# Scheduling of the deferred adaptive-modulation reductions against the branch-output matmuls

A Trainium2 kernel in Tile, reviewed for correctness before it was run.

## The reference

~~~python
import math
import jax, jax.numpy as jnp
from jax import lax
import numpy as np
D_MODEL = 1024
BATCH = 1
SEQ = 1024
DEPTH = 1
CHUNK = 64
D_CONV_A = D_MODEL
KERNEL_A = 31
D_INNER = 2 * D_MODEL
HEAD_DIM_SSM = 64
N_HEADS_SSM = D_INNER // HEAD_DIM_SSM
N_GROUPS = 4
D_STATE = 128
KERNEL_SSM = 4
D_XBC = D_INNER + 2 * N_GROUPS * D_STATE
D_IN_PROJ = 2 * D_CONV_A + D_INNER + D_XBC + N_HEADS_SSM
D_FF = 2816
KERNEL_FFN = 3
N_BRANCH = 2
N_MOD = 6
EPS = 1e-6
EPS_SSM_NORM = 1e-5
kernel_name = "hybrid_conformer_ssd_convffn_block"
def rmsnorm(x, g, eps=EPS):
    xf = x.astype(jnp.float32)
    y = xf * lax.rsqrt(jnp.mean(xf * xf, axis=-1, keepdims=True) + eps)
    return (y * g.astype(jnp.float32)).astype(x.dtype)
def layernorm(x, g, b, eps=EPS):
    xf = x.astype(jnp.float32)
    mu = jnp.mean(xf, axis=-1, keepdims=True)
    var = jnp.mean(jnp.square(xf - mu), axis=-1, keepdims=True)
    y = (xf - mu) * lax.rsqrt(var + eps)
    return (y * g.astype(jnp.float32) + b.astype(jnp.float32)).astype(x.dtype)
def causal_dwconv(x, w, b):
    k = w.shape[0]
    y = lax.conv_general_dilated(
        x, w[:, None, :].astype(x.dtype), window_strides=(1,), padding=[(k - 1, 0)],
        dimension_numbers=("NWC", "WIO", "NWC"), feature_group_count=x.shape[-1])
    return y + b
def modulate(h, shift, scale):
    return h * (1.0 + scale[:, None, :]) + shift[:, None, :]
def ssd_scan(xh, dt, a, bm, cm):
    bsz, seqlen, n_heads, hdim = xh.shape
    nc = seqlen // CHUNK
    hg = n_heads // N_GROUPS
    x = xh.astype(jnp.float32).reshape(bsz, nc, CHUNK, N_GROUPS, hg, hdim)
    dtc = dt.reshape(bsz, nc, CHUNK, N_GROUPS, hg)
    bc = bm.astype(jnp.float32).reshape(bsz, nc, CHUNK, N_GROUPS, D_STATE)
    cc = cm.astype(jnp.float32).reshape(bsz, nc, CHUNK, N_GROUPS, D_STATE)
    da = dtc * a.reshape(N_GROUPS, hg)
    acum = jnp.cumsum(da, axis=2)
    xdt = x * dtc[..., None]
    seg = acum[:, :, :, None] - acum[:, :, None, :]
    causal = jnp.tril(jnp.ones((CHUNK, CHUNK), dtype=bool))[None, None, :, :, None, None]
    decay = jnp.exp(jnp.where(causal, seg, -jnp.inf))
    cb = jnp.einsum("bclgn,bcsgn->bclsg", cc, bc)
    y_diag = jnp.einsum("bclsg,bclsgh,bcsghp->bclghp", cb, decay, xdt)
    decay_to_end = jnp.exp(acum[:, :, -1:] - acum)
    states = jnp.einsum("bclgn,bclgh,bclghp->bcghpn", bc, decay_to_end, xdt)
    chunk_decay = jnp.exp(acum[:, :, -1])
    def step(carry, inp):
        st, dec = inp
        new = carry * dec[..., None, None] + st
        return new, carry
    init = jnp.zeros((bsz, N_GROUPS, hg, hdim, D_STATE), jnp.float32)
    _, prev = lax.scan(step, init, (jnp.swapaxes(states, 0, 1), jnp.swapaxes(chunk_decay, 0, 1)))
    prev = jnp.swapaxes(prev, 0, 1)
    y_off = jnp.einsum("bclgn,bcghpn,bclgh->bclghp", cc, prev, jnp.exp(acum))
    return (y_diag + y_off).reshape(bsz, seqlen, n_heads, hdim)
def setup_inputs(seed: int = 0) -> dict:
    key = jax.random.key(seed)
    ks = jax.random.split(key, 32)
    def nrm(k, shape, scale):
        return jax.random.normal(k, shape, jnp.float32) * scale
    L = DEPTH
    dt_u = jax.random.uniform(ks[13], (L, N_HEADS_SSM), jnp.float32)
    dt0 = jnp.exp(dt_u * (math.log(0.1) - math.log(0.001)) + math.log(0.001))
    dt_bias = dt0 + jnp.log(-jnp.expm1(-dt0))
    return {
        "x": nrm(ks[0], (BATCH, SEQ, D_MODEL), 1.0),
        "c": nrm(ks[1], (BATCH, D_MODEL), 1.0),
        "w_ada": nrm(ks[2], (L, D_MODEL, N_MOD * D_MODEL), 0.5 * D_MODEL ** -0.5),
        "b_ada": nrm(ks[3], (L, N_MOD * D_MODEL), 0.02),
        "norm1_g": 1.0 + nrm(ks[4], (L, D_MODEL), 0.02),
        "w_in": nrm(ks[5], (L, D_MODEL, D_IN_PROJ), D_MODEL ** -0.5),
        "conv_a_w": nrm(ks[6], (L, KERNEL_A, D_CONV_A), KERNEL_A ** -0.5),
        "conv_a_b": nrm(ks[7], (L, D_CONV_A), 0.02),
        "ln_a_g": 1.0 + nrm(ks[8], (L, D_CONV_A), 0.02),
        "ln_a_b": nrm(ks[9], (L, D_CONV_A), 0.02),
        "w_a_out": nrm(ks[10], (L, D_CONV_A, D_MODEL), D_CONV_A ** -0.5),
        "b_a_out": nrm(ks[11], (L, D_MODEL), 0.02),
        "conv_ssm_w": nrm(ks[12], (L, KERNEL_SSM, D_XBC), KERNEL_SSM ** -0.5),
        "conv_ssm_b": nrm(ks[14], (L, D_XBC), 0.02),
        "dt_bias": dt_bias,
        "a_log": jnp.log(jax.random.uniform(ks[15], (L, N_HEADS_SSM), jnp.float32, 1.0, 16.0)),
        "d_skip": 1.0 + nrm(ks[16], (L, N_HEADS_SSM), 0.1),
        "ssm_norm_g": 1.0 + nrm(ks[17], (L, D_INNER), 0.02),
        "w_b_out": nrm(ks[18], (L, D_INNER, D_MODEL), D_INNER ** -0.5),
        "w_gate": nrm(ks[19], (L, D_MODEL, N_BRANCH * D_MODEL), D_MODEL ** -0.5),
        "b_gate": nrm(ks[20], (L, N_BRANCH * D_MODEL), 0.02),
        "w_o": nrm(ks[21], (L, D_MODEL, D_MODEL), D_MODEL ** -0.5),
        "norm2_g": 1.0 + nrm(ks[22], (L, D_MODEL), 0.02),
        "w_up": nrm(ks[23], (L, D_MODEL, 2 * D_FF), D_MODEL ** -0.5),
        "conv_ffn_w": nrm(ks[24], (L, KERNEL_FFN, 2 * D_FF), KERNEL_FFN ** -0.5),
        "conv_ffn_b": nrm(ks[25], (L, 2 * D_FF), 0.02),
        "w_down": nrm(ks[26], (L, D_FF, D_MODEL), D_FF ** -0.5),
        "norm_f_g": 1.0 + nrm(ks[27], (D_MODEL,), 0.02),
    }
def reference(x, c, w_ada, b_ada, norm1_g, w_in, conv_a_w, conv_a_b, ln_a_g, ln_a_b,
              w_a_out, b_a_out, conv_ssm_w, conv_ssm_b, dt_bias, a_log, d_skip,
              ssm_norm_g, w_b_out, w_gate, b_gate, w_o, norm2_g, w_up, conv_ffn_w,
              conv_ffn_b, w_down, norm_f_g):
    bsz, seqlen, _ = x.shape
    for i in range(DEPTH):
        mod = jax.nn.silu(c) @ w_ada[i] + b_ada[i]
        sh1, sc1, gt1, sh2, sc2, gt2 = jnp.split(mod, N_MOD, axis=-1)
        h = modulate(rmsnorm(x, norm1_g[i]), sh1, sc1)
        proj = h @ w_in[i]
        a_val, a_gate, z, xbc, dt_raw = jnp.split(
            proj, np.cumsum([D_CONV_A, D_CONV_A, D_INNER, D_XBC]).tolist(), axis=-1)
        u = a_val * jax.nn.sigmoid(a_gate)
        u = causal_dwconv(u, conv_a_w[i], conv_a_b[i])
        u = jax.nn.silu(layernorm(u, ln_a_g[i], ln_a_b[i]))
        out_a = u @ w_a_out[i] + b_a_out[i]
        xbc = jax.nn.silu(causal_dwconv(xbc, conv_ssm_w[i], conv_ssm_b[i]))
        xs, bm, cm = jnp.split(xbc, [D_INNER, D_INNER + N_GROUPS * D_STATE], axis=-1)
        xs_h = xs.reshape(bsz, seqlen, N_HEADS_SSM, HEAD_DIM_SSM)
        dt = jax.nn.softplus(dt_raw.astype(jnp.float32) + dt_bias[i].astype(jnp.float32))
        a = -jnp.exp(a_log[i].astype(jnp.float32))
        y = ssd_scan(xs_h, dt,  a,
                     bm.reshape(bsz, seqlen, N_GROUPS, D_STATE),
                     cm.reshape(bsz, seqlen, N_GROUPS, D_STATE))
        y = y + xs_h.astype(jnp.float32) * d_skip[i].astype(jnp.float32)[:, None]
        y = y.reshape(bsz, seqlen, D_INNER) * jax.nn.silu(z.astype(jnp.float32))
        yg = y.reshape(bsz, seqlen, N_GROUPS, D_INNER // N_GROUPS)
        yg = yg * lax.rsqrt(jnp.mean(yg * yg, axis=-1, keepdims=True) + EPS_SSM_NORM)
        y = (yg.reshape(bsz, seqlen, D_INNER) * ssm_norm_g[i].astype(jnp.float32)).astype(x.dtype)
        out_b = y @ w_b_out[i]
        g_a, g_b = jnp.split(jax.nn.sigmoid(h @ w_gate[i] + b_gate[i]), N_BRANCH, axis=-1)
        mix = (g_a * out_a + g_b * out_b) @ w_o[i]
        x = x + gt1[:, None, :] * mix
        h2 = modulate(rmsnorm(x, norm2_g[i]), sh2, sc2)
        up = causal_dwconv(h2 @ w_up[i], conv_ffn_w[i], conv_ffn_b[i])
        f_gate, f_val = jnp.split(up, 2, axis=-1)
        x = x + gt2[:, None, :] * ((jax.nn.silu(f_gate) * f_val) @ w_down[i])
    return rmsnorm(x, norm_f_g)
_first_inputs = setup_inputs
def setup_inputs(seed=0):
    import zlib
    import numpy as np
    out = dict(_first_inputs(seed))
    spreads = {}
    factors = {'norm1_g': 8.0,
     'conv_a_b': 8.0,
     'ln_a_g': 8.0,
     'ln_a_b': 8.0,
     'b_a_out': 8.0,
     'conv_ssm_b': 8.0,
     'd_skip': 5.162,
     'ssm_norm_g': 8.0,
     'b_gate': 8.0,
     'norm2_g': 8.0,
     'conv_ffn_b': 8.0,
     'norm_f_g': 3.118}
    for name, (base, spread) in spreads.items():
        noise = np.random.default_rng([zlib.crc32(name.encode()), seed]).standard_normal(out[name].shape)
        drawn = base * np.exp(spread * noise) if base else spread * noise
        out[name] = __import__('jax').numpy.asarray(drawn.astype(out[name].dtype))
    for name, factor in factors.items():
        out[name] = (out[name] * factor).astype(out[name].dtype)
    return out
_narrow_inputs = setup_inputs
def setup_inputs(seed=0):
    out = dict(_narrow_inputs(seed))
    wider = {'ln_a_g': 4.69,
     'ln_a_b': 4.47,
     'b_a_out': 3.19,
     'd_skip': 12.0,
     'ssm_norm_g': 3.09,
     'norm_f_g': 3.55}
    for name, times in wider.items():
        mean = out[name].mean()
        out[name] = (mean + times * (out[name] - mean)).astype(out[name].dtype)
    return out
_drawn_inputs = setup_inputs
def setup_inputs(seed=0):
    import zlib
    import numpy as np
    out = dict(_drawn_inputs(seed))
    spreads = {}
    factors = {'d_skip': 32.697}
    for name, (base, spread) in spreads.items():
        noise = np.random.default_rng([zlib.crc32(name.encode()), seed]).standard_normal(out[name].shape)
        drawn = base * np.exp(spread * noise) if base else spread * noise
        out[name] = __import__('jax').numpy.asarray(drawn.astype(out[name].dtype))
    for name, factor in factors.items():
        out[name] = (out[name] * factor).astype(out[name].dtype)
    return out
~~~

## The kernel before

This version passed the check below.

Parts that the change does not touch are left out, as marked.

~~~python
from contextlib import ExitStack
import concourse.bass as bass
import concourse.tile as tile
from concourse import mybir
from concourse._compat import with_exitstack
F32 = mybir.dt.float32
F32R = mybir.dt.float32r
AF = mybir.ActivationFunctionType
ALU = mybir.AluOpType
AX = mybir.AxisListType
PSUM = bass.MemoryType.PSUM
DRAM = bass.MemoryType.DRAM
P = 128
D = 1024
T = 1024
HT = 512
KD = D // P
NMOD = 6
NH = 32
NG = 4
HG = NH // NG
HD = 64
CL = 128
NC = T // CL
DFF = 2816
NF = DFF // P
KA = 31
KS = 4
KF = 3
KH = KD // 2
EPS = 1e-6
EPS_SSM = 1e-5
FILL = ("ppgp", "pgpgg", "pgpgg", "pggg")
ORDER = ("fafbfspfppfpafbsfppzpzpzz",) * 3 + ("fafbspfppfpabfsppzpzpzz",)
_COLS = [
# ... lines 36 to 41 left out
_OFF = {}
# ... lines 43 to 46 left out
NPAR = _n
@with_exitstack
def block_kernel(ctx: ExitStack, tc: tile.TileContext, x, xT, par, cst, dtp, w_ada, w_in, w_dt,
                 w_gate, w_a_out, w_b_out, w_o, w_up, w_down, w_dn, out):
    nc = tc.nc
    V, S, G, PE = nc.vector, nc.scalar, nc.gpsimd, nc.tensor
    cpool = ctx.enter_context(tc.tile_pool(name="cpool", bufs=1))
    hpool = ctx.enter_context(tc.tile_pool(name="hpool", bufs=16))
    wpool = ctx.enter_context(tc.tile_pool(name="wpool", bufs=3))
    tpool = ctx.enter_context(tc.tile_pool(name="tpool", bufs=2))
    small = ctx.enter_context(tc.tile_pool(name="small", bufs=2))
    dram = ctx.enter_context(tc.tile_pool(name="dram", bufs=1, space=DRAM))
    pctx, env = ExitStack(), {}
    def psum_pools(nd):
        pctx.close()
        for k, b in (("psd", nd), ("pss", 8 - 2 * nd)):
            env[k] = pctx.enter_context(tc.tile_pool(name=f"{k}{nd}", bufs=b, space=PSUM, reuse_waits="tile"))
    ctx.callback(pctx.close)
    psum_pools(2)
    def pair_psum():
        pctx.close()
        env["pss"] = None
        for i in (1, 2):
            env["pd", i] = pctx.enter_context(tc.tile_pool(name=f"pd{i}", bufs=2, space=PSUM, reuse_waits="tile"))
    def pair_ps(i, name):
        return env["pd", i].tile([P, T], F32, tag=f"pd{i}", name=name)
    def dense_ps(name):
        return env["psd"].tile([P, T], F32, tag="d", name=name)
    def small_ps(name):
        if env["pss"] is None:
            return pair_ps(2, name)[:, 0:HT]
        return env["pss"].tile([P, HT], F32, tag="s", name=name)
    def big_tmp(name):
        return tpool.tile([P, T], F32, tag="big", name=name)
    def h_tile(name, dtype=F32R):
        return hpool.tile([P, T], dtype, tag="h", name=name)
# ... lines 83 to 95 left out
    pars = cpool.tile([P, NPAR], F32, name="pars")
    csts = cpool.tile([P, 3 * P], F32, name="csts")
    neghalf = cpool.tile([P, 8], F32, name="neghalf")
# ... lines 99 to 106 left out
    def rstd_a(ps, scale, eps, name):
        n = ps.shape[-1] // P
        junk = small.tile([P, 4, P], F32, tag="junk", name=f"{name}_junk")[:, 0:n]
        mul(junk, ps.rearrange("p (a b) -> p a b", a=n), idb[:, 0:n])
        ms = small.tile([P, 4], F32, tag="ms", name=f"{name}_ms")[:, 0:n]
        V.tensor_reduce(ms, junk, AX.X, ALU.add)
        V.tensor_scalar(ms, ms, scale, eps, ALU.mult, ALU.add)
        rs = small.tile([P, 4], F32, tag="rs", name=f"{name}_rs")[:, 0:n]
        env["pow"] = G.tensor_tensor(rs, ms, neghalf[:, 0:n], ALU.pow)
        dg = small.tile([P, 4, P], F32, tag="junk", name=f"{name}_dg")[:, 0:n]
        mul(dg, idb[:, 0:n], rs.unsqueeze(2).broadcast_to([P, n, P]))
        return dg
    def rstd_b(dg, name):
        dg = dg.rearrange("p a b -> p (a b)")
        ps = small_ps(f"{name}_row")[:, 0:dg.shape[-1]]
        PE.matmul(ps, ones, dg, start=True, stop=True)
        return ps
    def col_sum(sqs, name):
        ps = small_ps(f"{name}_sum")[:, 0:sqs[0].shape[-1]]
        for i, q in enumerate(sqs):
            PE.matmul(ps, ones, q, start=i == 0, stop=i == len(sqs) - 1)
        return ps
    jobs = []
    fetched = {}
    def w_tile(name):
        return wpool.tile([P, 1024], F32R, tag=name.split("_")[0], name=name)
    def job(fn, ap=None, tag=None, make=w_tile):
        jobs.append((fn, ap, tag, make))
    def raw_load(ap, tag):
        raw = wpool.tile([P, 1024], F32, tag="raw", name=f"raw_{tag}", bufs=2)
# ... lines 137 to 139 left out
    def fetch(i, raw=None, tag=None):
        make = w_tile
        if raw is None:
            ap, tag, make = jobs[i][1:]
            raw = raw_load(ap, tag)
        whi, wlo = (make(f"{n}_{tag}")[:, 0:raw.shape[-1]] for n in ("whi", "wlo"))
        split(raw, whi, wlo)
        fetched[i] = (whi, wlo)
    def fetch_ahead(i, n=3):
        for k in range(i, len(jobs)):
            if jobs[k][1] is None:
                continue
            if k not in fetched:
                fetch(k)
            n -= 1
            if n == 0:
                break
    def run_jobs(i0=0):
        for i in range(i0, len(jobs)):
            fn, ap = jobs[i][:2]
            if ap is None:
                fn()
            else:
                fetch_ahead(i)
                fn(fetched.pop(i))
    def dense(outs, w, xs, w0=0, stride=P, after={}):
        whi, wlo = w
        nk = len(xs)
        for k in range(nk):
            a, b = xs[k]
            lh = whi[:, w0 + k * stride:w0 + k * stride + P]
            ll = wlo[:, w0 + k * stride:w0 + k * stride + P]
            for ps, sl in outs:
                PE.matmul(ps, lh, a[:, sl], start=k == 0, stop=False)
                PE.matmul(ps, lh, b[:, sl], start=False, stop=False)
            for ps, sl in outs:
                PE.matmul(ps, ll, a[:, sl], start=False, stop=k == nk - 1)
            if k in after:
                after[k]()
    def dense2(ps, w, xs, **kw):
        dense([(ps[:, hsl(q)], hsl(q)) for q in range(2)], w, xs, **kw)
    mod = cpool.tile([P, NMOD * KD], F32, name="mod")
    sc = cpool.tile([P, KD], F32, name="sc")
    th = cpool.tile([P, KD], F32, name="th")
    S.activation(th, col("c", 0, KD), AF.Tanh, scale=0.5)
    stt(sc, th, 1.0, col("c", 0, KD), ALU.add, ALU.mult)
    V.tensor_scalar(sc, sc, 0.5, None, ALU.mult)
    def halve(name, i, n):
        V.tensor_scalar(col(name, i, n), col(name, i, n), 0.5, None, ALU.mult)
    def ada_step(acc, raw, k):
        if k == 0:
            V.tensor_scalar(acc, raw, sc[:, 0:1], None, ALU.mult)
        else:
            stt(acc, raw, sc[:, k:k + 1], acc, ALU.mult, ALU.add)
    def ada_end(q, acc):
        for hh in range(2):
            ps = small_ps(f"ada_ps{q}_{hh}")
            for j in range(4):
                PE.transpose(ps[:, j * P:(j + 1) * P], acc[:, (4 * hh + j) * P:(4 * hh + j + 1) * P], ident)
            m = mod[:, q * KD + 4 * hh:q * KD + 4 * hh + 4]
            V.tensor_reduce(m, ps.rearrange("p (a b) -> p a b", a=4), AX.X, ALU.add)
            add(m, m, col("b_ada", q * KD + 4 * hh, 4))
    def row_sum(ps, col_k, raw, k):
        kp = 32 * (k % 4)
        PE.matmul(ps[kp:kp + 32], col_k.broadcast_to([P, 32]), raw, start=k < 4, stop=k >= 4)
    def rows_to_cols(ps, dst, rows):
        n = dst.shape[-1]
        S.copy(rows, ps)
        pt = small_ps("rows_t")[:, 0:n * P]
        for j in range(n):
            PE.transpose(pt[:, j * P:(j + 1) * P], rows[:, j * P:(j + 1) * P], ident)
        V.tensor_reduce(dst, pt.rearrange("p (a k r) -> p a k r", a=n, k=4)[:, :, :, 0], AX.X, ALU.add)
    def ada_rows(ps, q, k):
# ... lines 213 to 222 left out
    def pool(name, bufs, c=sctx):
        return c.enter_context(tc.tile_pool(name=name, bufs=bufs, reuse_waits="tile"))
    xp, bcp, cvp, s1 = pool("xp", 6), pool("bcp", 2), pool("cvp", 4), pool("s1", 1)
    ip = pool("ip", 1, ictx)
    wdts = ip.tile([P, KD, NH], F32, name="wdts")
    nc.sync.dma_start(wdts, w_dt)
    hf32 = ip.tile([P, KD, T], F32, name="hf32")
    cst2 = ip.tile([P, 3 * P], F32, name="cst2")
    dtps = ip.tile([P, 2, NH], F32, name="dtps")
    xtok, raws = [], {}
    def any_tile(i, name):
        return xp.tile([P, T], F32, tag="x", name=name) if i < 6 else cvp.tile([P, T], F32, tag="cv", name=name)
    for i in range(KD):
        xtok.append(any_tile(i, f"xtok{i}"))
        nc.sync.dma_start(xtok[i], x[i])
    first_gates = (14, 15)
    raw_g = []
    for q in (1, 0):
# ... lines 241 to 243 left out
        if q:
            for m in first_gates:
                raw_g.append(bcp.tile([P, T], F32, tag="bc", name=f"raw_ga{m}"))
# ... lines 247 to 249 left out
    ssq = cpool.tile([P, KD], F32, name="ssq")
    rs1 = cpool.tile([P, KD], F32, name="rs1")
    for i in range(KD):
# ... lines 253 to 256 left out
        for kk in range(2):
            ps = small_ps(f"xt_ps{i}_{kk}")
            for k in range(4):
                c0 = (4 * kk + k) * P
                PE.transpose(ps[:, k * P:(k + 1) * P], xtok[i][:, c0:c0 + P], ident)
            dst, src = hf32[:, 4 * kk:4 * kk + 4, i * P:(i + 1) * P], ps.rearrange("p (a b) -> p a b", a=4)
            if kk:
# ... lines 264 to 271 left out
    A1 = cpool.tile([P, KD], F32, name="A1")
    stt(A1, mod[:, KD:2 * KD], 1.0, col("norm1_g", 0, KD), ALU.add, ALU.mult)
    halve("b_gate", 0, 16)
    for k in range(KD):
# ... lines 276 to 280 left out
        stt(lo, f, sa, hi.bitcast(F32), ALU.mult, ALU.subtract)
        hs.append((hi, lo))
    gb = cpool.tile([P, 2], F32, name="gb")
    gps = []
    def shift_sum(ks):
        if not gps:
            gps.append([small_ps(f"ada_ps0_{h}") for h in range(2)])
        for k in ks:
            ada_rows(gps[0], 0, k)
    def shift_end():
        ada_rows_end(gps.pop(), 0)
    def bias_sum():
        ps = small_ps("gb_ps")[:, 0:2 * P]
        for i in range(2):
            for k in range(KD):
                row_sum(ps[:, i * P:(i + 1) * P], mod[:, k:k + 1], raw_g[i][:, k * P:(k + 1) * P], k)
        gps.append(ps)
    def bias_end():
        rows_to_cols(gps.pop(), gb, ip.tile([P, 2 * P], F32, name="gb_rows"))
        stt(gb, gb, 0.5, col("b_gate", first_gates[0], 2), ALU.mult, ALU.add)
    def first_gates_job():
        ps = [dense_ps(f"g_ps{m}") for m in first_gates]
        ws = [fetched.pop(("g", i)) for i in range(2)]
        dense2(ps[0], ws[0], hs, after={5: lambda: shift_sum(range(4)), 7: lambda: shift_sum(range(4, KD))})
        dense2(ps[1], ws[1], hs, after={0: shift_end, 2: bias_sum, 4: bias_end})
# ... lines 306 to 316 left out
    yd = dram.tile([16, P, T], F32, name="yd")
    gd = dram.tile([16, P, T], F32, name="gd")
    cud = dram.tile([KD, P, T], F32, name="cud")
    job(first_gates_job)
    dt, acum, mid, cd, dte = (s1.tile([P, NC, NH], F32, name=n) for n in ("dt", "acum", "mid", "cd", "dte"))
    acd = dram.tile([NH, T], F32, name="acd")
    cums, lower, upper = (cst2[:, i * P:(i + 1) * P] for i in range(3))
    dts = {}
    def dt_product():
        dt_ps = dense_ps("dt_ps")
        for k in range(KD):
            kp = 32 * (k % 4)
            for h in range(2):
                PE.matmul(dt_ps[kp:kp + NH, hsl(h)], wdts[:, k], hf32[:, k, hsl(h)], start=k < 4, stop=k >= 4)
        S.copy(hf32[:, 0], dt_ps)
    def dt_softplus():
        psx = [small_ps(f"dt_tok{i}") for i in range(2)]
        for c in range(NC):
            PE.transpose(psx[c // 4][:, (c % 4) * P:(c % 4 + 1) * P], hf32[:, 0, c * CL:(c + 1) * CL], ident)
        xv, ev, zv, wv, qv = (hf32[:, 1 + n // 4, 256 * (n % 4):256 * (n % 4) + 256].rearrange(
            "p (c h) -> p c h", c=NC) for n in range(5))
# ... lines 338 to 353 left out
        stt(dt, qv, 2.0, xv, ALU.mult, ALU.add)
        dts["da"] = ev
        stt(ev, dt, -1.0, ea.unsqueeze(1).broadcast_to([P, NC, NH]), ALU.mult, ALU.mult)
    def dt_sums():
        daf = dts["da"].rearrange("p c h -> p (c h)")
        psa, psb = small_ps("acum_ps"), small_ps("tot_ps")
        PE.matmul(psa[:, 0:256], cums, daf, start=True, stop=True)
        PE.matmul(psa[:, 256:512], lower, daf, start=True, stop=True)
        PE.matmul(psb[:, 0:256], upper, daf, start=True, stop=True)
        PE.matmul(psb[:, 256:512], ones, daf, start=True, stop=True)
        ch = lambda q, i: q[:, 256 * i:256 * i + 256].rearrange("p (c h) -> p c h", c=NC)
        S.copy(acum, ch(psa, 0))
        S.copy(mid, ch(psa, 1))
        S.activation(cd, ch(psb, 1), AF.Exp)
        sub(dte, ch(psb, 0), acum)
        S.activation(dte, dte, AF.Exp)
    def dt_rows():
        acT = hf32[0:NH, 3]
        for hf in range(2):
            pst = small_ps(f"acT{hf}")
            for c in range(4):
                PE.transpose(pst[0:NH, c * CL:(c + 1) * CL], acum[:, 4 * hf + c, :], ident)
            S.copy(acT[:, hsl(hf)], pst[0:NH, :])
            nc.sync.dma_start(acd[:, hsl(hf)], acT[:, hsl(hf)])
        ictx.close()
        env["sp"] = pool("sp", 1)
    acb = {}
    acb_seq = [(hf, HG * g + q) for g in range(NG) for hf in range(2) for q in range(HG)]
    def acb_get(i):
        for k in range(i, min(i + 3, len(acb_seq))):
            if k not in acb:
                hf, h = acb_seq[k]
                acb[k] = env["sp"].tile([P, HT], F32, tag="acb", name=f"acb{hf}_{h}", bufs=4)
                nc.sync.dma_start(acb[k], acd[h:h + 1, hsl(hf)].broadcast_to([P, HT]))
        return acb[i]
    bg = []
    def bg_run(n):
        for _ in range(min(n, len(bg))):
            bg.pop(0)[1]()
    def bg_drain(i):
        while bg and bg[0][0] <= i:
            bg.pop(0)[1]()
    def xbc_job(t, mk):
        def fn(w):
            dst = mk()
            ps = dense_ps(f"xbc_ps{t}")
            dense2(ps, w, hs)
            wc = lambda i: col("conv_ssm_w", t * KS + i)
            S.activation(dst, ps, AF.Identity, scale=wc(KS - 1), bias=col("conv_ssm_b", t))
            for j in range(1, KS):
                stt(dst[:, j:], ps[:, :T - j], wc(KS - 1 - j), dst[:, j:], ALU.mult, ALU.add)
            S.activation(dst, dst, AF.Silu)
            bg_run(6)
        job(fn, w_in[32 + t], f"in{32 + t}")
    def pair_jobs(i):
        st = {}
        def gate(w):
            ps = dense_ps(f"ag_ps{i}")
            dense2(ps, w, hs)
            st["t"] = big_tmp(f"ag_t{i}")
            S.activation(st["t"], ps, AF.Tanh, scale=0.5)
            bg_run(4)
        def val(w):
            ps = dense_ps(f"av_ps{i}")
            dense2(ps, w, hs)
            bg_drain(i - 2)
            u = cvp.tile([P, T], F32, tag="cv", name=f"u{i}")
            stt(u, st["t"], 1.0, ps, ALU.add, ALU.mult)
            cu = cvp.tile([P, T], F32, tag="cv", name=f"cu{i}")
            wc = lambda n: col("conv_a_w", i * KA + n)
            bg.append((i, lambda: S.activation(cu, u, AF.Identity, scale=wc(KA - 1), bias=col("conv_a_b", i))))
            for j in range(1, KA):
                bg.append((i, lambda j=j: stt(cu[:, j:], u[:, :T - j], wc(KA - 1 - j), cu[:, j:],
                                              ALU.mult, ALU.add)))
            bg.append((i, lambda: nc.sync.dma_start(cud[i], cu)))
            bg_run(4)
        job(gate, w_in[8 + i], f"in{8 + i}")
        job(val, w_in[i], f"in{i}")
    def gate_job(m):
        def fn(w):
# ... lines 434 to 437 left out
            nc.scalar.dma_start(gd[m], tt)
            bg_run(4)
        job(fn, w_gate[m], f"ga{m}")
    def e5(name):
        return env["sp"].tile([P, 4, P], F32, tag="e5", name=name, bufs=4)
    hd = lambda q: q.rearrange("p (h d) -> p h d", h=HG)
    def ssd_pieces(g, st):
# ... lines 445 to 447 left out
        def prep(hf):
            b = st["b"]
            btok = env["sp"].tile([P, 4, P], F32, tag="btok", name=f"btok{g}_{hf}")
            psb = small_ps(f"btok_ps{g}_{hf}")
            for i in range(4):
                cc = 4 * hf + i
                PE.transpose(psb[:, i * P:(i + 1) * P], b[:, cc * CL:(cc + 1) * CL], ident)
            S.copy(btok, psb.rearrange("p (a b) -> p a b", a=4))
            psc = small_ps(f"cb_ps{g}_{hf}")
            for i in range(4):
                sl = slice((4 * hf + i) * CL, (4 * hf + i + 1) * CL)
                PE.matmul(psc[:, i * P:(i + 1) * P], b[:, sl], st["c"][:, sl], start=True, stop=True)
            cur["cbm"] = cbm = env["sp"].tile([P, 4, P], F32, tag="cbm", name=f"cbm{g}_{hf}")
            mul(cbm, psc.rearrange("p (a b) -> p a b", a=4), tri.unsqueeze(1).broadcast_to([P, 4, P]))
            cur["xdt"] = env["sp"].tile([P, 4, 512], F32, tag="xdt", name=f"xdt{g}_{hf}")
            cur["prev"] = prev = env["sp"].tile([P, 4, 512], F32, tag="prev", name=f"prev{g}_{hf}")
# ... lines 464 to 466 left out
        def tokens(hf, ii):
            xs, xdt = st["xs"], cur["xdt"]
            for i in ii:
                cc = 4 * hf + i
                pst = small_ps(f"xtok_ps{g}_{cc}")
                for j in range(4):
                    PE.transpose(pst[:, j * P:(j + 1) * P], xs[j][:, cc * CL:(cc + 1) * CL], ident)
                mul(hd(xdt[:, i]), hd(pst), dt[:, cc, hr].unsqueeze(2).broadcast_to([P, HG, HD]))
                if cc < NC - 1:
                    cur["xdd", i] = xdd = e5(f"xdd{g}_{cc}").rearrange("p a b -> p (a b)")
                    mul(hd(xdd), hd(xdt[:, i]), dte[:, cc, hr].unsqueeze(2).broadcast_to([P, HG, HD]))
        def states(hf):
            prev = cur["prev"]
            for i in range(4):
                cc = 4 * hf + i
                if cc == NC - 1:
                    continue
                xdd = cur.pop(("xdd", i))
                pst = small_ps(f"st_ps{g}_{cc}")
                PE.matmul(pst, cur["btok"][:, i], xdd, start=True, stop=True)
                if i < 3:
                    nxt = prev[:, i + 1]
                else:
                    cur["carry"] = nxt = env["sp"].tile([P, 512], F32, tag="carry", name=f"carry{g}")
# ... lines 491 to 495 left out
        def pair(hf, j):
            xdt, prev, cbm = cur["xdt"], cur["prev"], cur["cbm"]
            E = e5(f"E{g}_{hf}_{j}").rearrange("p a b -> p (a b)")
            psy = small_ps(f"yd_ps{g}_{hf}_{j}")
            decs = []
            for e in range(2):
# ... lines 502 to 511 left out
                mul(dec, dec, cbm)
                decs.append(dec)
            for i in range(4):
                for e in range(2):
                    PE.matmul(psy[e * HD:(e + 1) * HD, i * CL:(i + 1) * CL],
                              xdt[:, i, (2 * j + e) * HD:(2 * j + e + 1) * HD], decs[e][:, i],
                              start=True, stop=True)
# ... lines 519 to 522 left out
            for i in range(i0, 4):
                cc = 4 * hf + i
                PE.matmul(pso[:, i * CL:(i + 1) * CL], prev[:, i, j * P:(j + 1) * P],
                          st["c"][:, cc * CL:(cc + 1) * CL], start=True, stop=True)
            mul(E[:, i0 * CL:], E[:, i0 * CL:], pso[:, i0 * CL:])
            ysl = slice(hf * HT + i0 * CL, (hf + 1) * HT)
            add(yt[:, ysl], yt[:, ysl], E[:, i0 * CL:])
        for hf in range(2):
            pieces.append(lambda hf=hf: (prep(hf), tokens(hf, (0, 1))))
            pieces.append(lambda hf=hf: tokens(hf, (2, 3)))
            pieces.append(lambda hf=hf: states(hf))
            for j in range(4):
                pieces.append(lambda hf=hf, j=j: pair(hf, j))
        return pieces
    def z_jobs(g, st):
        def mk(j):
            m = 16 + 4 * g + j
            def fn(w):
# ... lines 541 to 546 left out
                if j == 0:
                    st["sq"] = env["sp"].tile([P, T], F32, tag="ysq", name=f"ysq{g}")
                    S.activation(st["sq"], yt, AF.Square)
                else:
                    q = big_tmp(f"ysq{g}_{j}")
                    S.activation(q, yt, AF.Square)
                    add(st["sq"], st["sq"], q)
                bg_run(4)
            job(fn, w_in[m], f"in{m}")
        for j in range(4):
# ... lines 557 to 571 left out
    for g in range(NG):
        st = {"xs": [None] * 4}
        def mk_x(st, g, j):
            def fn():
                st["xs"][j] = xp.tile([P, T], F32, tag="x", name=f"xs{g}_{j}")
                return st["xs"][j]
            return fn
        def mk_bc(st, g, n):
            def fn():
                st[n] = bcp.tile([P, T], F32, tag="bc", name=f"{n}{g}")
                return st[n]
            return fn
        for t, mk in [(16 + g, mk_bc(st, g, "b")), (20 + g, mk_bc(st, g, "c"))] + [
                (4 * g + j, mk_x(st, g, j)) for j in range(4)]:
            xbc_job(t, mk)
            if late:
                job(late.pop(0))
        pieces = ssd_pieces(g, st)
        n0 = len(jobs)
        for f in FILL[g]:
            if f == "p":
                pair_jobs(pairs.pop(0))
            else:
                gate_job(gates.pop(0))
        n1 = len(jobs)
        late = z_jobs(g, st)
        fill, zs = jobs[n0:n1], jobs[n1:]
        del jobs[n0:]
        for o in ORDER[g]:
            if o == "f":
                jobs.append(fill.pop(0))
            elif o == "z":
                jobs.append(zs.pop(0))
            else:
                job(pieces.pop(0))
        assert not (fill or zs or pieces)
    job(lambda: bg_run(len(bg)))
    while gates:
        gate_job(gates.pop(0))
        if late:
            job(late.pop(0))
    while late:
        job(late.pop(0))
    job(lambda: merge_pools())
    job(lambda: y_raw(0))
    def merge_pools():
        sctx.close()
        env["xp2"] = xctx.enter_context(tc.tile_pool(name="xp2", bufs=8, reuse_waits="tile", side="right"))
        env["mp"] = mctx.enter_context(tc.tile_pool(name="mp", bufs=11, reuse_waits="tile"))
        env["yr"] = mctx.enter_context(tc.tile_pool(name="yr", bufs=4, reuse_waits="tile"))
    def m_tile(name, dtype=F32):
        return env["mp"].tile([P, T], dtype, tag="m", name=name)
    def ada_bg(q):
        st = {}
        def load(k):
            st[k] = m_tile(f"ada_{q}_{k}")
            nc.sync.dma_start(st[k], w_ada[k, :, q * D:(q + 1) * D])
        def step(k):
            if k == 0:
                st["acc"] = m_tile(f"ada_acc{q}")
                load(0)
            if k + 1 < KD:
                load(k + 1)
            ada_step(st["acc"], st.pop(k), k)
        for k in range(KD):
            bg.append((0, lambda k=k: step(k)))
        bg.append((0, lambda: ada_end(q, st["acc"])))
    accs = [None] * KD
    ys = {}
    def yr_tile(name, dtype=F32):
        return env["yr"].tile([P, T], dtype, tag="yr", name=name)
    raw_y = {}
    def y_raw(hk, ks=range(4)):
        for k in ks:
            raw_y[hk, k] = yr_tile(f"y_in{hk}_{k}")
            nc.sync.dma_start(raw_y[hk, k], yd[8 * hk + k])
    def y_load(hk):
        def fn():
            ys[hk] = []
            for k in range(KD):
                hi, lo = h_tile(f"y_hi{hk}_{k}"), h_tile(f"y_lo{hk}_{k}")
                split(raw_y[hk, k], hi, lo)
                ys[hk].append((hi, lo))
                if k + 4 < KD:
                    y_raw(hk, (k + 4,))
        return fn
    def bo_job(hk, m):
        def fn(w):
            ps = dense_ps(f"bo_ps{hk}_{m}")
            dense2(ps, w, ys[hk])
            if hk == 0:
                accs[m] = m_tile(f"acc{m}")
                S.copy(accs[m], ps)
            else:
                gt = big_tmp(f"gb{m}")
                nc.sync.dma_start(gt, gd[8 + m])
                add(accs[m], accs[m], ps)
                stt(accs[m], gt, 1.0, accs[m], ALU.add, ALU.mult)
            bg_run(6)
        job(fn, w_b_out[hk, m], f"bo{hk}_{m}")
    cus = []
    def ln_load():
        for k in range(KD):
            t = env["xp2"].tile([P, T], F32, tag="x2", name=f"cu_in{k}")
            nc.sync.dma_start(t, cud[k])
            cus.append(t)
    def layer_norm():
        st = {}
        put = lambda f: bg.append((0, f))
        def sums(k):
            if k == 1:
                st["s"] = m_tile("ln_s")
                add(st["s"], cus[0], cus[1])
            else:
                add(st["s"], st["s"], cus[k])
        for k in range(1, KD):
            put(lambda k=k: sums(k))
        def center(h):
            ps = small_ps(f"ln_sum{h}")
            PE.matmul(ps, ones, st["s"][:, hsl(h)], start=True, stop=True)
            for k in range(KD):
                stt(cus[k][:, hsl(h)], ps, -1.0 / D, cus[k][:, hsl(h)], ALU.mult, ALU.add)
        for h in range(2):
            put(lambda h=h: center(h))
        def square(k):
            if k == 0:
                st["q"] = m_tile("ln_sq")
                S.activation(st["q"], cus[k], AF.Square)
            else:
                q = big_tmp(f"ln_sq{k}")
                S.activation(q, cus[k], AF.Square)
                add(st["q"], st["q"], q)
        for k in range(KD):
            put(lambda k=k: square(k))
        def scale(h):
# ... lines 707 to 715 left out
        for k in range(KD):
            put(lambda k=k: S.activation(cus[k], cus[k], AF.Silu, bias=col("ln_a_b", k)))
    us = []
    def u_split():
        for k in range(KD):
            hi, lo = h_tile(f"u_hi{k}"), h_tile(f"u_lo{k}")
            split(cus[k], hi, lo)
            us.append((hi, lo))
    ms = [None] * KD
    def ao_job(m):
        def fn(w):
            ps = dense_ps(f"ao_ps{m}")
            dense2(ps, w, us)
            gt = big_tmp(f"gta{m}")
            nc.sync.dma_start(gt, gd[m])
            sv = big_tmp(f"sa{m}")
            S.activation(sv, ps, AF.Identity, bias=col("b_a_out", m))
            stt(sv, gt, 1.0, sv, ALU.add, ALU.mult)
            add(accs[m], accs[m], sv)
            mk = yr_tile if m < 2 else m_tile if m < 6 else h_tile
            hi, lo = mk(f"mix_hi{m}", F32R), mk(f"mix_lo{m}", F32R)
            split(accs[m], hi, lo)
            ms[m] = (hi, lo)
        job(fn, w_a_out[m], f"ao{m}")
    job(y_load(0))
    job(ln_load)
    job(layer_norm)
    for q in (2, 4, 3, 5):
        job(lambda q=q: ada_bg(q))
    for m in range(KD):
        bo_job(0, m)
        if m == 2:
            job(lambda: y_raw(1))
    job(y_load(1))
    for m in range(KD):
        bo_job(1, m)
    job(lambda: bg_run(len(bg)))
    job(u_split)
    for m in range(KD):
        ao_job(m)
    gt1 = cpool.tile([P, KD], F32, name="gt1")
    A2 = cpool.tile([P, KD], F32, name="A2")
    x2 = []
    sh = {}
    n2 = {}
    x2d = dram.tile([KD, P, T], F32, name="x2d")
    actd = dram.tile([NF, P, T], F32, name="actd")
    def x2_load():
        V.tensor_scalar(gt1, mod[:, 2 * KD:3 * KD], 0.5, None, ALU.mult)
        stt(A2, mod[:, 4 * KD:5 * KD], 1.0, col("norm2_g", 0, KD), ALU.add, ALU.mult)
        for k in range(KD):
            t = env["xp2"].tile([P, T], F32, tag="x2", name=f"x2_{k}")
            nc.sync.dma_start(t, xT[k])
            x2.append(t)
        for n in ("A11", "A12"):
            sh[n] = tuple([h_tile(f"{n}_{e}{i}") for i in range(2)] for e in ("hi", "lo"))
    def sh_part(n, k):
        return tuple(t[k // 2][:, hsl(k % 2)] for t in sh[n])
    def o_job(h, m):
        def fn(w):
            ps = small_ps(f"o_ps{h}_{m}")
            dense([(ps, hsl(h))], w, ms)
            stt(x2[m][:, hsl(h)], ps, gt1[:, m:m + 1], x2[m][:, hsl(h)], ALU.mult, ALU.add)
            nc.sync.dma_start(x2d[m][:, hsl(h)], x2[m][:, hsl(h)])
            if m == 0:
                n2[h] = m_tile(f"n2_sq{h}")[:, 0:HT]
                S.activation(n2[h], x2[m][:, hsl(h)], AF.Square)
            else:
                q = big_tmp(f"n2_q{h}_{m}")[:, 0:HT]
                S.activation(q, x2[m][:, hsl(h)], AF.Square)
                add(n2[h], n2[h], q)
        job(fn, w_o[m], f"o{h}_{m}")
    def norm2_a(h):
        n2["dg", h] = rstd_a(col_sum([n2[h]], f"n2_{h}"), 1.0 / D, EPS, f"n2_{h}")
    def shift2(k):
        return mod[:, 3 * KD + k:3 * KD + k + 1]
    def norm2_half(h, k):
# ... lines 793 to 820 left out
    PROD = {"P1": ("W11", "A11"), "P2": ("W21", "A12"), "P3": ("W22", "S4"), "P4": ("U4", "A22"),
            "P5": ("U1", "S1"), "P6": ("U2", "S2"), "P7": ("U3", "S3")}
    NPRE = 5
# ... lines 824 to 833 left out
    AHEAD = 4
# ... lines 835 to 847 left out
    def u_tile(n, i):
        return us_raw.setdefault(i, {}).setdefault(n, env["up"].tile([P, HT], F32, tag=n, name=f"{n}_{i}", bufs=1))
    def u_raw(i):
        t = [wpool.tile([P, 1024], F32, tag="raw", name=f"u_raw{i}_{j}", bufs=2) for j in range(2)]
        us_raw[i] = {"U2": t[0][:, hsl(0)], "U1": t[0][:, hsl(1)], "U3": t[1][:, hsl(0)]}
    def u_chain(i, *names):
# ... lines 854 to 857 left out
        for step in (1, 2):
            for n in names:
                if step < len(terms[n]):
                    G.dma_start(us_raw[i][n], terms[n][step], accum_op=ALU.add)
        if "U4" in names:
            G.dma_start(us_raw[i]["U4"], us_raw[i]["U2"], accum_op=ALU.add)
    def u_sums(i):
        rg, rv = raw_load(w_up[i], f"up{i}"), raw_load(w_up[NF + i], f"up{NF + i}")
        w11, w21, w12, w22 = rg[:, hsl(0)], rg[:, hsl(1)], rv[:, hsl(0)], rv[:, hsl(1)]
        u = {n: env["up"].tile([P, HT], F32, tag=n, name=f"{n}_{i}", bufs=1) for n in ("U2", "U4", "U1", "U3")}
# ... lines 868 to 871 left out
    def prep(s):
        if s >= len(slots):
            return
        i, n = slots[s]
# ... lines 876 to 880 left out
        else:
            r0 = hsl(0 if w[1] == "1" else 1)
            src = env["up"].tile([P, HT], F32, tag="r", name=f"{w}_{i}", bufs=2)
            nc.sync.dma_start(src, w_up[(i if w[2] == "1" else NF + i)][:, r0])
        split(src, *half_tile(s))
    def product(s, ps, first):
        i, n = slots[s]
        hi, lo = (t[:, hsl(s % 2)] for t in pw[s // 2])
        for k in range(KH):
            a, b = sh_part(PROD[n][1], k)
            sl = slice(k * P, (k + 1) * P)
            PE.matmul(ps, hi[:, sl], a, start=first and k == 0, stop=False, skip_group_check=not first)
            PE.matmul(ps, hi[:, sl], b, start=False, stop=False, skip_group_check=not first)
            PE.matmul(ps, lo[:, sl], a, start=False, stop=k == KH - 1, skip_group_check=not first)
        if s % 2:
            pw.pop(s // 2)
    def conv(m, ps, name, sign):
        dst = env["fp"].tile([P, T], F32, tag="cv", name=f"up{m}", bufs=4)
# ... lines 899 to 903 left out
    pred = dram.tile([NPRE, P, T], F32, name="pred")
    def r_tile(name):
        return env["up"].tile([P, HT], F32, tag="r", name=name, bufs=2)
# ... lines 907 to 931 left out
    def slot(s):
# ... lines 933 to 948 left out
        elif n == "P5" and "t1" in q:
            S.copy(q["d1"][:, hsl(0)], q.pop("t1"))
        elif n == "P7":
            z = small.tile([P, 4, P], F32, tag="junk", name=f"z{i}").rearrange("p a b -> p (a b)")
# ... lines 953 to 964 left out
        if "v" in q and "g" in q:
            mul(q["g"], q["g"], q["v"])
            nc.sync.dma_start(actd[i], q["g"])
            qst.pop(i)
    run_jobs()
    jobs.clear()
    mctx.close()
    pair_psum()
    hp2 = fctx.enter_context(tc.tile_pool(name="hp2", bufs=12, reuse_waits="tile"))
    env["up"] = fctx.enter_context(tc.tile_pool(name="upw", bufs=1, reuse_waits="tile"))
    def s_tiles(n, tile):
        sh[n] = tuple([tile(f"{n}_{e}{i}") for i in range(2)] for e in ("hi", "lo"))
    def hp2_tile(name, dtype=F32R):
        return hp2.tile([P, T], dtype, tag="h", name=name)
# ... lines 979 to 982 left out
    power = env["pow"].ins
    with tc.issue_after(power):
        u_chain(0, "U2", "U1", "U3", "U4")
    pre_slot(1)
    with tc.issue_after(power):
        pre_weights(3)
    pre_slot(2)
# ... lines 990 to 1004 left out
    u_raw(1)
    with tc.issue_after(power):
        u_chain(1, "U2", "U1", "U3")
    pre_slot(4)
# ... lines 1009 to 1036 left out
    env["fp"] = xctx.enter_context(tc.tile_pool(name="fp", bufs=1, reuse_waits="tile", side="right"))
    for s in range(10, len(slots)):
        if s + AHEAD == 16:
            u_chain(1, "U4")
# ... lines 1041 to 1045 left out
    env["xp2"] = ctx.enter_context(tc.tile_pool(name="xp3", bufs=8, reuse_waits="tile", side="right"))
    ap = ctx.enter_context(tc.tile_pool(name="ap", bufs=12, reuse_waits="tile"))
    ar = ctx.enter_context(tc.tile_pool(name="ar", bufs=3, reuse_waits="tile"))
    x2.clear()
    acts = []
    def ap_tile(name, dtype=F32R):
        return ap.tile([P, T], dtype, tag="h", name=name)
    def ar_tile(name):
        return ar.tile([P, T], F32, tag="ar", name=name)
    def act_load(n):
        for _ in range(n):
            i = len(acts)
            raw = ar_tile(f"act{i}")
            nc.gpsimd.dma_start(raw, actd[i])
            mk = ap_tile if 8 <= i < 14 else h_tile
            acts.append((mk(f"act_hi{i}"), mk(f"act_lo{i}")))
            split(raw, *acts[i])
    def x2_reload():
        for m in range(KD):
            x2.append(env["xp2"].tile([P, T], F32, tag="x2", name=f"x3_{m}"))
# ... lines 1066 to 1074 left out
    def last_group(k0, n, wd):
# ... lines 1076 to 1079 left out
        def tail_b(q, m0, m1):
            sl = parts[q]
            if m0 == 0:
                env["row", q] = rstd_b(env["dg", q], f"nf{q}")
            row = env["row", q]
            for m in range(m0, m1):
                stt(x2[m][:, sl], x2[m][:, sl], col("norm_f_g", m), row, ALU.mult, ALU.mult)
                nc.sync.dma_start(out[m][:, sl], x2[m][:, sl])
        def part(q, m):
            sl = parts[q]
            wide = sl.stop - sl.start
            def fn(w=None):
                if q == 0:
                    keep.append(w)
                ps = dense_ps(f"dn_ps{k0}_{q}_{m}")[:, 0:wide]
                dense([(ps, sl)], keep[m], acts[k0:k0 + n])
                stt(x2[m][:, sl], ps, gt2[:, m:m + 1], x2[m][:, sl], ALU.mult, ALU.add)
                if m == 0:
                    sq = ar_tile(f"f_sq{q}")[:, 0:wide]
                    sqs[q] = [sq]
                else:
                    sq = big_tmp(f"f_q{q}_{m}")[:, 0:wide]
                S.activation(sq, x2[m][:, sl], AF.Square)
                if m == KD - 1:
                    sqs[q].append(sq)
                elif m:
                    add(sqs[q][0], sqs[q][0], sq)
# ... lines 1107 to 1178 left out
_NAMES = ["x", "xT", "par", "cst", "dtp", "w_ada", "w_in", "w_dt", "w_gate", "w_a_out", "w_b_out", "w_o",
          "w_up", "w_down", "w_dn"]
def kernel(**inputs):
    import numpy as np
    import concourse.bacc as bacc
    from concourse.bass_utils import run_bass_kernel_spmd
    nc = bacc.Bacc("TRN2", target_bir_lowering=False, num_devices=1)
    laid = _layout(np, **{k: np.asarray(v) for k, v in inputs.items()})
    arrays, args = {}, []
    for name, a in zip(_NAMES, laid):
        arrays[f"in_{name}"] = a
        args.append(nc.dram_tensor(f"in_{name}", a.shape, mybir.dt.from_np(a.dtype), kind="ExternalInput").ap())
    args.append(nc.dram_tensor("out_0", (KD, P, T), F32, kind="ExternalOutput").ap())
    with tile.TileContext(nc) as tc:
        block_kernel(tc, *args)
    r = run_bass_kernel_spmd(nc, [arrays], core_ids=[0])
    return np.ascontiguousarray(r.results[0]["out_0"].reshape(D, T).T).reshape(1, T, D)
~~~

## The change

The modulation vectors for `q` in (2, 4, 3, 5) are accumulated on the vector engine in the background of the `bo_job` products, and each ends in eight PE transposes, two reductions and two bias adds. The change takes that ending out of the background queue and puts it on a list, `ends`. The next job runs the list after its own matmuls are traced, with an issue-order edge behind the last of them, so the tensor queue does not stall in front of a dense product waiting for the accumulator. `bg_run` stops while an ending is pending, and `bg_flush` plus one extra job after the first `ao_job` pick up whatever remains.

~~~diff
--- before.py
+++ after.py
@@ -172,9 +172,9 @@
             for ps, sl in outs:
                 PE.matmul(ps, lh, a[:, sl], start=k == 0, stop=False)
                 PE.matmul(ps, lh, b[:, sl], start=False, stop=False)
             for ps, sl in outs:
-                PE.matmul(ps, ll, a[:, sl], start=False, stop=k == nk - 1)
+                env["mm"] = PE.matmul(ps, ll, a[:, sl], start=False, stop=k == nk - 1)
             if k in after:
                 after[k]()
     def dense2(ps, w, xs, **kw):
         dense([(ps[:, hsl(q)], hsl(q)) for q in range(2)], w, xs, **kw)
@@ -386,10 +386,13 @@
                 acb[k] = env["sp"].tile([P, HT], F32, tag="acb", name=f"acb{hf}_{h}", bufs=4)
                 nc.sync.dma_start(acb[k], acd[h:h + 1, hsl(hf)].broadcast_to([P, HT]))
         return acb[i]
     bg = []
+    ends = []
     def bg_run(n):
         for _ in range(min(n, len(bg))):
+            if ends:
+                break
             bg.pop(0)[1]()
     def bg_drain(i):
         while bg and bg[0][0] <= i:
             bg.pop(0)[1]()
@@ -620,8 +623,12 @@
         env["mp"] = mctx.enter_context(tc.tile_pool(name="mp", bufs=11, reuse_waits="tile"))
         env["yr"] = mctx.enter_context(tc.tile_pool(name="yr", bufs=4, reuse_waits="tile"))
     def m_tile(name, dtype=F32):
         return env["mp"].tile([P, T], dtype, tag="m", name=name)
+    def run_ends():
+        with tc.issue_after(env["mm"].ins):
+            while ends:
+                ends.pop(0)()
     def ada_bg(q):
         st = {}
         def load(k):
             st[k] = m_tile(f"ada_{q}_{k}")
@@ -634,9 +641,9 @@
                 load(k + 1)
             ada_step(st["acc"], st.pop(k), k)
         for k in range(KD):
             bg.append((0, lambda k=k: step(k)))
-        bg.append((0, lambda: ada_end(q, st["acc"])))
+        bg.append((0, lambda: ends.append(lambda: ada_end(q, st["acc"]))))
     accs = [None] * KD
     ys = {}
     def yr_tile(name, dtype=F32):
         return env["yr"].tile([P, T], dtype, tag="yr", name=name)
@@ -666,8 +673,9 @@
                 gt = big_tmp(f"gb{m}")
                 nc.sync.dma_start(gt, gd[8 + m])
                 add(accs[m], accs[m], ps)
                 stt(accs[m], gt, 1.0, accs[m], ALU.add, ALU.mult)
+            run_ends()
             bg_run(6)
         job(fn, w_b_out[hk, m], f"bo{hk}_{m}")
     cus = []
     def ln_load():
@@ -748,12 +756,18 @@
             job(lambda: y_raw(1))
     job(y_load(1))
     for m in range(KD):
         bo_job(1, m)
-    job(lambda: bg_run(len(bg)))
+    def bg_flush():
+        while bg:
+            run_ends()
+            bg_run(len(bg))
+    job(bg_flush)
     job(u_split)
     for m in range(KD):
         ao_job(m)
+        if m == 0:
+            job(run_ends)
     gt1 = cpool.tile([P, KD], F32, name="gt1")
     A2 = cpool.tile([P, KD], F32, name="A2")
     x2 = []
     sh = {}
~~~

## The check

The check is the build for the chip, then a run in the instruction-level simulator with its race detector on. The run must end, and the outputs must be finite and agree with the reference within bounds. The ways it can end:

A. it passes
B. a data race: two accesses to the same memory (SBUF, PSUM or DRAM) that nothing orders, a PSUM bank conflict among them
C. a semaphore race: a wait that different increments can meet, or an increment or clear that is not ordered with a wait and can change what the wait sees
D. deadlock or hang: instructions wait on each other for ever, whether the build finds the cycle, the simulator stops, or the run times out
E. NaN or inf turns up in an output or on the way
F. wrong values: finite, but they differ from the reference by more than the check allows
G. a read of memory that was never written or still holds another tile's data, or an access out of bounds
H. the build refuses the kernel: no space, an operand or instruction that the hardware rules do not allow, or a check of the builder such as low-precision accumulation
I. the chip stops the program with an error

## The review, before the run

**Does every ending run, before its reader?** The visible layer-norm items number 7 sums, 2 centers, 8 squares and 8 Silus. With `stat` and `scale` queued once per half each, that makes 29. The four `ada_bg` calls add 4 × 9 = 36, for 65 in all.

The sixteen `bo_job` calls offer 16 × 6 = 96 places. Each of the four breaks wastes at most five, so at most 85 are needed. Traced by job:
- Jobs 0–4 take 30 items, and job 5 takes six more, ending on step 6 of q=2.
- Job 6 takes the last two items of q=2; job 7 runs that ending and six steps of q=4; job 8 takes the last three items.
- q=3 and q=5 repeat this pattern, and job 13 runs the last ending.

A different hidden count is also covered. `while bg: run_ends(); bg_run(len(bg))` removes at least one item per trip, so it terminates. An ending left with `bg` empty is caught by `job(run_ends)` after `ao_job(0)`. The readers of `mod` columns 2–5 (`x2_load`, `shift2`, `gt2`) are defined after the `ao_job` loop and appear to be queued after it, so writes are traced before reads.

**Slots of tag "m" (11).** This is the place that deserves the least trust, because the accumulator now lives across the next job's `accs[m] = m_tile(...)`.
- At `accs[6]`: six accs, one accumulator, at most two loads and the new tile make 10.
- At `accs[7]`: seven accs, one accumulator, two loads and the new tile make 11.
- In the second half: eight accs, one accumulator and two loads make 11, as before.

The next q's `step(0)` cannot be traced before the previous `ada_end`. `bg_run` breaks on `if ends:`, and `run_ends()` stands before `bg_run(6)`. Two accumulators are therefore never both needed alongside two loads in code order.

A leftover ending at `ao_job(0)` gives 8 + 1, because `m < 2` uses `yr_tile`. At `ao_job(5)` there are three accs and eight mix tiles, 11, with no accumulator left. Code order is feasible and the tag keeps that order, so no slot cycle appears.

**Issue edge.** `env["mm"]` is the last low-part matmul of a dense call traced earlier, so every edge points backwards. That matmul needs weights, `ys` or `us`, and a "d" slot, none of which depends on the pending transposes. No cycle forms. The transposes share no data with it, so the edge need not carry synchronisation; the waits on `acc` and on the PSUM slot still come from tile tracking. An empty `with tc.issue_after(...)` traces nothing. `.ins` is already read from an instruction result in `env["pow"].ins`; the matmul result is used the same way, which is a small build risk.

**PSUM.** `ada_end` takes two `small_ps` tiles of 512 fp32, one 2 KiB bank each, apart from the "d" tiles. The Trainium skill's "PSUM — Partial Sum Buffer" page says a starting matmul clears flags only in its own bank and quadrants, so no open dense group is disturbed. The order of "s" tiles is unchanged: layer-norm tiles first, then the endings in q order.

**Closures.** `q` and `st` are per-call locals of `ada_bg`, so the nested lambda has no late binding across q. `st["acc"]` is not replaced before use.

**Job list.** The added job has `ap` None. `fetch_ahead` skips it, and `run_jobs` calls it without arguments. Keys in `fetched` are job indices taken at run time, so they do not shift.

**Earlier users of `bg_run`.** `ends` is filled only by `ada_bg`, after `merge_pools`; the convolution items never see the break. `bg_drain` ignores `ends`, but it is used only in `val`.

**Numerics and initialisation.** The arithmetic, shapes and operands are the same as before. All six `mod` groups are still written once.

Chances: A 91%, B 1%, C 1%, D 3%, E 0.5%, F 1%, G 0.5%, H 2%, I 0%.
Forecast: A.

## The result

The version passed the check. It also gave the right result on a Trainium2 chip.

## Why

**Endings against their readers.** The endings write `mod` through `add(m, m, col("b_ada", ...))`. The printed readers of these `mod` groups, `x2_load` and `shift2`, are defined after the `ao_job` loop; the lines that form `gt2` are left out, and its printed use comes later still.

The queue holds 29 layer-norm items, with `stat` and `scale` queued once per half each, and 4 × 9 modulation items. Counting `bo_job` calls from 0, the trips run as follows:
- Calls 0 to 4 take items 1–30, and call 5 takes items 31–36. The last of these is step 6 of q=2.
- Call 6 takes step 7 of q=2 and its ending item, then breaks, and call 7 runs that ending and steps 0–5 of q=4. Call 8 takes steps 6 and 7 and the ending item, then breaks.
- Calls 9 and 10 do the same for q=3, and calls 11 and 12 for q=5. Call 13 runs the last ending.

On this count `bg_flush` and the job after `ao_job(0)` find nothing to do. They matter only if the hidden lines queue more.

**The accumulator's slot.** Pool `mp` has 11 slots of tag "m". An accumulator now stays live until the following job, so two of them must not meet once all eight `accs` are live. The `if ends: break` inside the loop of `bg_run` keeps them apart; `run_ends()` before `bg_run(6)` empties the list, so that the queue moves on in the same job. At the first step of q=3, call 9 has eight `accs`, one accumulator and the loads for k=0 and k=1, which makes 11.

Testing `ends` only once, on entry to `bg_run`, would be a small slip. Call 7 would then go on from the q=4 ending item into step 0 of q=3. Eight `accs`, two accumulators and two loads are 12 tiles for 11 slots, and the code that frees the old accumulator comes later. Whether reordering would rescue that build was not run.

**The issue edge.** `tc.issue_after(env["mm"].ins)` reads the entry when `run_ends` is called. In `bo_job` that is the last matmul of the dense product just traced, so the edge points backwards in code order. That product reads `w` and `ys[hk]` and writes a "d" tile, and none of these comes from the pending ending. A matmul that needed `mod` values from the ending would have to be traced after it, and an edge onto such a matmul would close a cycle.

The edge only sets issue order on the tensor engine. The wait of the transposes on `acc`, and of the vector reduction on the transposes, still comes from tile tracking.

**PSUM.** Each ending uses two `small_ps` tiles of 512 fp32, one bank each, in a different pool from the dense tiles. The dense group is closed by `stop=k == nk - 1` before the transposes are traced. Layer-norm tiles still precede the endings, and the endings keep their q order.

**Closures.** `q` and `st` belong to one call of `ada_bg`, so a delayed `ada_end(q, st["acc"])` sees its own accumulator. With one `st` shared by all calls, the ending would depend on the break as well, since the next `step(0)` replaces `st["acc"]`.

**Not settled.** No run with the break, the flush or the issue edge removed is shown. The need for the break rests on counting, the flush is idle on the count above, and the effect of the edge is not shown. Several tiles and queue items lie in lines left out. Nothing shown gives a time, so the gain from the new order is unknown.

## On a chip

A simulator pass does not show the timing between engines on silicon, and the Trainium skill's PSUM page says that two engines in one bank and quadrant at once raise an error rather than wait. Here the separate small and dense tiles in the code, and the semaphores that Tile draws, keep them apart, and the reported chip run gave the right result. How often the chip run was repeated is not shown.

## The review in hindsight

The forecast was right. The deciding step was the slot count together with "`bg_run` breaks on `if ends:`, and `run_ends()` stands before `bg_run(6)`", which shows that a second accumulator is never traced while the first waits. The job-by-job count then placed every ending before `u_split`.

Two details are loose, without changing the answer. At `accs[7]` the review counts "two loads" and reaches 11. In code order no load is outstanding there, because call 6 took step 7 and the ending item of q=2, so the figure is 9. The count also leaves out `ln_s` and `ln_sq`, which use the same tag. On this count they live within calls 0 to 3, if the hidden `scale` is the last reader of `ln_sq`. Even if both lasted into call 4, with five `accs`, one accumulator and two loads, the total would be 10.

The review relies on the break but does not point out that its place inside the loop matters. Call 7 is where that place is first needed.

## What to carry to other kernels

When the last use of a tile is moved to a later point, count the tiles of its tag again at every allocation between the old place and the new one, and find the line that stops the next owner from starting early. When an issue-order edge is added, check that the instruction it points to comes earlier in code order and needs nothing that the delayed work produces. Also check that the delayed list is emptied before the first reader on every path, leftovers included.
